# A change to a kernel

A Trainium2 kernel in Tile. Each change is traced through the code before it is run; then its result is given, and at the end why.

## The inputs

From the reference program:

~~~python
D_MODEL = 1024
BATCH = 1
SEQ = 256
DEPTH = 2
GRID_W = 64
CTX_LEN = 256
N_BRANCH = 3
MLA_HEADS = 8
MLA_Q_RANK = 384
MLA_KV_RANK = 256
MLA_NOPE = 64
MLA_ROPE = 32
MLA_V = 64
DIFF_HEADS = 4
DIFF_QK = 64
DIFF_V = 128
RET_HEADS = 4
RET_K = 64
RET_V = 128
RET_CHUNK = 128
BRANCH_W = 512
D_FF = 2816
N_MOD = 9
ROPE_BASE = 10000.0
Q_BLOCK = 128
EPS = 1e-6
PROJ_SIZES = (MLA_Q_RANK, MLA_KV_RANK, MLA_ROPE,
              DIFF_HEADS * 2 * DIFF_QK, DIFF_HEADS * 2 * DIFF_QK, DIFF_HEADS * DIFF_V,
              RET_HEADS * RET_K, RET_HEADS * RET_K, RET_HEADS * RET_V, RET_HEADS * RET_V,
              N_BRANCH * D_MODEL)
PROJ_DIM = sum(PROJ_SIZES)
kernel_name = 'hybrid_mla_diff_retention_trunk'
_drawn_inputs = setup_inputs
def setup_inputs(seed: int = 0) -> dict:
    key = jax.random.key(seed)
    ks = jax.random.split(key, 26)
    f32 = jnp.float32
    d, nl = D_MODEL, DEPTH
    def nrm(i, shape, scale):
        return jax.random.normal(ks[i], shape, f32) * scale
    def gain(i, shape):
        return 1.0 + 0.02 * jax.random.normal(ks[i], shape, f32)
    base_decay = jnp.log(-jnp.log1p(-jnp.exp2(-5.0 - jnp.arange(RET_HEADS, dtype=f32))))
    return {
        'x': nrm(0, (BATCH, SEQ, d), 1.0),
        'c': nrm(1, (BATCH, d), 1.0),
        'ctx': nrm(2, (BATCH, CTX_LEN, d), 1.0),
        'c_ctx': nrm(3, (d,), 1.0),
        'ada_w': nrm(4, (nl, d, N_MOD * d), 0.5 * d ** -0.5),
        'ada_b': nrm(5, (nl, N_MOD * d), 0.02),
        'norm_gain': gain(6, (nl, 3, d)),
        'ffn1_w1': nrm(7, (nl, d, D_FF), d ** -0.5),
        'ffn1_w3': nrm(8, (nl, d, D_FF), d ** -0.5),
        'ffn1_w2': nrm(9, (nl, D_FF, d), D_FF ** -0.5),
        'ffn2_w1': nrm(10, (nl, d, D_FF), d ** -0.5),
        'ffn2_w3': nrm(11, (nl, d, D_FF), d ** -0.5),
        'ffn2_w2': nrm(12, (nl, D_FF, d), D_FF ** -0.5),
        'w_in': nrm(13, (nl, d, PROJ_DIM), d ** -0.5),
        'mla_q_norm': gain(14, (nl, MLA_Q_RANK)),
        'mla_w_qb': nrm(15, (nl, MLA_Q_RANK, MLA_HEADS * (MLA_NOPE + MLA_ROPE)), MLA_Q_RANK ** -0.5),
        'mla_kv_norm': gain(16, (nl, MLA_KV_RANK)),
        'mla_w_kvb': nrm(17, (nl, MLA_KV_RANK, MLA_HEADS * (MLA_NOPE + MLA_V)), MLA_KV_RANK ** -0.5),
        'diff_lambda': nrm(18, (nl, 4, DIFF_QK), 0.1),
        'diff_norm': gain(19, (nl, DIFF_V)),
        'ret_decay': base_decay + 0.05 * jax.random.normal(ks[20], (nl, 2, RET_HEADS), f32),
        'ret_norm': gain(21, (nl, RET_V)),
        'w_branch': nrm(22, (nl, N_BRANCH, BRANCH_W, d), BRANCH_W ** -0.5),
        'w_out': nrm(23, (nl, d, d), d ** -0.5),
        'final_norm': gain(24, (d,)),
    }
def setup_inputs(seed=0):
    import zlib
    import numpy as np
    out = dict(_drawn_inputs(seed))
    spreads = {}
    factors = {'norm_gain': 5.802,
     'mla_q_norm': 8.0,
     'mla_kv_norm': 8.0,
     'diff_norm': 54.358,
     'ret_norm': 8.0,
     'final_norm': 8.084}
    for name, (base, spread) in spreads.items():
        noise = np.random.default_rng([zlib.crc32(name.encode()), seed]).standard_normal(out[name].shape)
        drawn = base * np.exp(spread * noise) if base else spread * noise
        out[name] = jnp.asarray(drawn.astype(out[name].dtype))
    for name, factor in factors.items():
        out[name] = (out[name] * factor).astype(out[name].dtype)
    return out
~~~

## The kernel

This version passes the check below. Parts that the changes do not touch are left out, as marked.

~~~python
import heapq
import math
from collections import deque
from contextlib import ExitStack, nullcontext
import numpy as np
import concourse.bacc as bacc
import concourse.bass as bass
import concourse.tile as tile
from concourse import bass_utils, mybir
F32 = mybir.dt.float32
F32R = mybir.dt.float32r
BF16 = mybir.dt.bfloat16
AF = mybir.ActivationFunctionType
ALU = mybir.AluOpType
AX = mybir.AxisListType
ET = mybir.EngineType
D = 1024
KD = 8
SEQ = 256
CTX = 256
T = SEQ + CTX
DEPTH = 2
DFF = 2816
NFF = DFF // 128
FF_GROUPS = ((0, 8), (8, 15), (15, 22))
NMOD = 9
EPS = 1e-6
STRASSEN = ((1, 0),)
ST_GROUPS = ((0, 6), (6, 12), (12, 16), (16, 22))
GRID_W = 64
ROPE_BASE = 10000.0
RET_ORDER = [*range(0, 16), *range(32, 48), *range(16, 32), *range(48, 64)]
BW = 512
MLA_SCALE = 96 ** -0.5
GAP_DIFF = (1200, 1500)
GAP_RET = 6000
GAP_MLA = 2600
SLACK_DIFF = 2500
SLACK_MLA = 1500
LAG = (1500, 3000)
WARMTH = (5, 6, 7)
STEP = 700
WARM = 8
PIECE = 256
HOLD = 4
EST = 1.2
DEEP = (2, 2, 2)
AT = (1, 3)
KEEP = (2, 1, 1, 4, 2, 4, 2)
HOOK = (2.2, 0.9)
ALL = slice(0, 128)
HX = slice(0, SEQ)
HC = slice(SEQ, T)
SM_GAIN = 0
SM_ADAB = 24
SM_QN = SM_ADAB + 72
SM_KVN = SM_QN + 3
SM_DN = SM_KVN + 2
SM_RN = SM_DN + 1
SM_DEC = SM_RN + 1
SM_LAM = SM_DEC + 8
SM_FIN = SM_LAM + 256
SM_W = SM_FIN + 8
FM_DIFF_Q, FM_DIFF_K, FM_RET_Q, FM_RET_K, FM_RET_G, FM_P0, FM_P1, FM_GATE = 0, 4, 8, 10, 12, 16, 19, 21
N_FM = 45
CB_ID = 0
CB_SEL = 128
CB_DC, CB_DS, CB_RC, CB_RS, CB_MC, CB_MS = (136 + 256 * i for i in range(6))
CB_POS = 136 + 256 * 6
CB_W = CB_POS + 8
class Builder:
    TAGS = {"sq": ("a", 2, T), "mod": ("a", 2, T), "silu": ("b", 2, T), "th": ("b", 2, T), "on": ("b", 2, T),
            "gg": ("c", 3, T), "PT": ("c", 3, T), "junk": ("c", 3, T), "P": ("p", 4, T), "acc": ("acc", 2, T), "tail": ("b", 2, T), "s1": ("a", 2, T), "sw": ("a", 2, T), "sv": ("kc", 1, T), "su": ("b", 2, T),
            "kctx": ("kc", 1, T), "krope": ("kc", 1, T), "diag": ("diag", 2, 128), "zr": ("d", 2, SEQ),
            "kd": ("d", 2, SEQ), "rt": ("e", 2, SEQ), "state": ("e", 2, SEQ),
            "lamj": ("diag", 2, 128)}
    def __init__(self, ctx, tc, a):
        self.tc, self.nc, self.a = tc, tc.nc, a
        mk = lambda name, bufs, **kw: ctx.enter_context(tc.tile_pool(name=name, bufs=bufs, **kw))
# ... lines 80 to 87 left out
        self.ps_mm = mk("ps_mm", 3, space=bass.MemoryType.PSUM)
        self.ps_s = mk("ps_s", 2, space=bass.MemoryType.PSUM)
        self.ps_t = mk("ps_t", 2, space=bass.MemoryType.PSUM)
        self.ps_o = mk("ps_o", 1, space=bass.MemoryType.PSUM)
        self.dp = mk("dp", 2, space=bass.MemoryType.DRAM)
        self.clock = {"pe": 0.0, "dve": 0.0, "act": 0.0}
        self.events = []
        self.seq = 0
        self.busy = False
        self.fillq = deque()
        self.adaq = iter(())
        self.owed = 0.0
    def tick(self, ns):
        self.clock["pe"] += ns
        if self.busy:
            return
        while self.events and self.events[0][0] <= self.clock["pe"]:
            self.fire()
    def fire(self):
        t, _, fn = heapq.heappop(self.events)
        self.clock["pe"] = max(self.clock["pe"], t)
        self.busy = True
        fn()
        self.busy = False
    def at(self, t, fn):
        heapq.heappush(self.events, (max(t, self.clock["pe"]), self.seq, fn))
        self.seq += 1
    def est(self, eng, ns, after):
        self.clock[eng] = max(self.clock[eng], after) + ns * EST + 60
        return self.clock[eng]
    def fill_step(self):
        while self.fillq:
            if next(self.fillq[0], self) is self:
                self.fillq.popleft()
            else:
                return True
        return False
    def advance(self):
        if self.events and self.events[0][0] <= self.clock["pe"]:
            self.fire()
        elif not self.fill_step():
            if not self.events:
                return False
            self.fire()
        return True
    def until(self, cond):
        while not cond():
            if not self.advance():
                raise RuntimeError("nothing left to do")
    def until_t(self, t):
        while self.clock["pe"] < t:
            if not (self.events and self.events[0][0] <= t) and not self.fillq:
                self.clock["pe"] = t
                return
            self.advance()
    def drain(self, fills=False):
        while self.events or (fills and self.fillq):
            self.advance()
    def gap(self, ns):
        t = self.clock["pe"] + ns
        while self.clock["pe"] < t and self.fill_step():
            pass
    def pair(self, name, dt=F32R, pool=None):
        return (pool or self.qkv).tile([128, 2, T], dt, tag="pair", name=name)
    def mm_bank(self):
        return self.ps_mm.tile([128, T], F32, tag="mm", name="mm")
    def s_bank(self):
        return self.ps_s.tile([128, T], F32, tag="s", name="s")
    def t_bank(self):
        return self.ps_t.tile([128, T], F32, tag="t", name="t")
    def o_bank(self):
        return self.ps_o.tile([128, T], F32, tag="o", name="o")
    def tmp(self, name, dt=F32):
        tag, bufs, w = self.TAGS[name]
        return self.tp.tile([128, w * (2 if dt == BF16 else 1)], dt, tag=tag, name=name, bufs=bufs)
    def small(self, w, tag, bufs=3):
        return self.sp.tile([128, w], F32, tag=tag, name=tag, bufs=bufs)
    def unit(self, src, n=1024, big=False, pool=False):
        nc = self.nc
        raw = self.rawp.tile([128, 1024], F32, tag="raw", name="raw")
        nc.sync.dma_start(raw[:, :n], src)
        if big:
            hi, lo = (self.qkv.tile([128, 1024], F32R, tag="pair", name="wx") for _ in range(2))
        else:
            hi, lo = (self.wp.tile([128, 1024], F32R, tag=g, name=g) for g in ("whi", "wlo"))
# ... lines 173 to 179 left out
    def mm(self, out, lhsT, rhs, start=True, stop=True, **kw):
        self.nc.tensor.matmul(out, lhsT=lhsT, rhs=rhs, start=start, stop=stop, **kw)
        return max(214.0, out.shape[-1] * 1.67)
    def mm3(self, out, sh, sl, mh, ml, start, stop, **kw):
        nc = self.nc
        nc.tensor.matmul(out, lhsT=sl, rhs=mh, start=start, stop=False, **kw)
        nc.tensor.matmul(out, lhsT=sh, rhs=ml, start=False, stop=False, **kw)
        nc.tensor.matmul(out, lhsT=sh, rhs=mh, start=False, stop=stop, **kw)
        return 3 * max(107.0, out.shape[-1] * 0.422)
    def gemm(self, out, w, acts, cols, m=128, off=0):
        hi, lo = w
        nk = len(acts)
        c = 0.0
        for k, p in enumerate(acts):
            ws = slice(off + k * m, off + (k + 1) * m)
            c += self.mm3(out[:, cols], hi[:, ws], lo[:, ws], p[:, 0, cols], p[:, 1, cols], k == 0, k == nk - 1)
            if k % 2 == 1 or k == nk - 1:
                self.tick(c)
                c = 0.0
                yield
    def run(self, g):
        for _ in g:
            pass
    def consts(self):
        nc, a, cp = self.nc, self.a, self.cp
        cb = cp.tile([128, CB_W], F32, name="cb")
        self.cb = cb
        self.ident = cb[:, CB_ID:CB_ID + 128]
        self.ones = cp.tile([128, 128], F32, name="ones")
        nc.vector.memset(self.ones, 1.0)
        nc.scalar.activation(self.small(1, "lut", 1), self.ones[:, 0:1], AF.Silu)
        self.ct = cp.tile([128, KD, 2], F32, name="ct")
        nc.scalar.dma_start(self.ct, a["ct"])
        self.sm = [cp.tile([128, SM_W], F32, name=f"sm{l}") for l in range(DEPTH)]
        self.neghalf = cp.tile([128, 4], F32, name="neghalf")
        nc.gpsimd.memset(self.neghalf, -0.5)
        self.mods = [cp.tile([128, 2, NMOD, KD], F32, name=f"mods{l}") for l in range(DEPTH)]
        self.gs = [cp.tile([128, 2, 3, KD], F32, name=f"gs{l}") for l in range(DEPTH)]
    def load_x(self):
        self.xT = []
        for k in range(KD):
            t = self.xp.tile([128, T], F32, tag="x", name="x")
            self.nc.sync.dma_start(t, self.a["xc"][k])
            self.xT.append(t)
        self.nc.sync.dma_start(self.cb[:, 0:CB_DC], self.a["consts"][:, 0:CB_DC])
        self.nc.sync.dma_start(self.sm[0], self.a["smalls"][0])
    def late_consts(self):
        nc, a = self.nc, self.a
        nc.sync.dma_start(self.cb[:, CB_DC:], a["consts"][:, CB_DC:])
        for l in range(1, DEPTH):
            nc.sync.dma_start(self.sm[l], a["smalls"][l])
    def cond(self, queue):
        nc = self.nc
        out = []
        for s in range(2):
            t = self.qkv.tile([128, 1024], F32, tag="pair", name="cond")
            queue.dma_start(t, self.a["cvec"][s].to_broadcast([128, 1024]))
            nc.scalar.activation(t, t, AF.Silu)
            out.append(t)
        return out
    def ada_dot(self, l, m, k, raw, cond, streams):
        junk = self.tmp("junk", BF16)
        for s in streams:
            self.nc.vector.scalar_tensor_tensor(out=junk, in0=raw, scalar=1.0, in1=cond[s], op0=ALU.mult, op1=ALU.mult,
                                                accum_out=self.mods[l][:, s, m, k:k + 1])
    def ada(self, l, mods, cond):
        nc, a = self.nc, self.a
        M, sm = self.mods[l], self.sm[l]
        self.araw = [self.qkv.tile([128, 1024], F32, tag="pair", name="araw") for _ in range(2)]
        for m in mods:
            ns = (0,) if l == DEPTH - 1 and m > 4 else (0, 1)
            for k in range(KD):
                raw = self.araw[k % 2]
                nc.sync.dma_start(raw, a["ada"][l, m, k])
                self.ada_dot(l, m, k, raw, cond, ns)
                if k < KD - 1:
                    yield len(ns)
            for s in ns:
                d = M[:, s, m, :]
                nc.vector.tensor_tensor(out=d, in0=d, in1=sm[:, SM_ADAB + m * KD:SM_ADAB + (m + 1) * KD], op=ALU.add)
                if m in (1, 4, 7):
                    j = m // 3
                    nc.vector.scalar_tensor_tensor(out=self.gs[l][:, s, j, :], in0=d, scalar=1.0,
                                                   in1=sm[:, SM_GAIN + j * KD:SM_GAIN + (j + 1) * KD],
                                                   op0=ALU.add, op1=ALU.mult)
                elif m in (2, 5, 8):
                    nc.vector.tensor_scalar_mul(d, d, 0.5)
            yield len(ns)
    def hook(self, n):
        self.owed += 2 * n
        while self.owed > 0:
            d = next(self.adaq, None)
            if d is None:
                self.owed = 0.0
                return
            self.owed -= d
    def sumsq(self, acc, chunk, cols, first, tail=None):
        nc = self.nc
        if tail is not None:
            nc.scalar.activation(tail[:, cols], chunk[:, cols], AF.Square)
        elif first:
            nc.scalar.activation(acc[:, cols], chunk[:, cols], AF.Square)
        else:
            sq = self.tmp("sq")
            nc.scalar.activation(sq[:, cols], chunk[:, cols], AF.Square)
            nc.vector.tensor_tensor(out=acc[:, cols], in0=acc[:, cols], in1=sq[:, cols], op=ALU.add)
    def rstd(self, sums, n, scale, tag):
        nc = self.nc
        ms = self.small(4, "ms")
        nc.vector.tensor_scalar(out=ms[:, :n], in0=sums, scalar1=scale, scalar2=EPS, op0=ALU.mult, op1=ALU.add)
        r = self.small(4, tag)
        nc.gpsimd.tensor_tensor(out=r[:, :n], in0=ms[:, :n], in1=self.neghalf[:, :n], op=ALU.pow)
        return r
    def spread(self, R, r, n):
        c = 0.0
        for b in range(n):
            c += self.mm(R[:, b * 128:(b + 1) * 128], r[:, b:b + 1].to_broadcast([128, 128]), self.ident)
        return c
    def norm_chain(self, acc, nfeat, cols, apply, lag=1300, tail=None, warm=None):
        nc = self.nc
        n = (cols.stop - cols.start) // 128
        def busy(i):
            if warm:
                o = self.o_bank()
                for _ in range(warm[i]):
                    self.mm(o[:, 0:128], self.ones, self.ident)
# ... lines 306 to 320 left out
        def bcast(r):
            R = self.t_bank()
            self.tick(self.spread(R, r, n))
            busy(2)
            apply(R)
        self.at(self.clock["pe"] + lag, sums)
    def modulate(self, out, chunk, R, gs, sh, cols, keep=None):
        nc = self.nc
        n = cols.stop - cols.start
# ... lines 330 to 340 left out
    def split(self, out, src, cols):
        nc = self.nc
        hi, lo = out[:, 0, cols], out[:, 1, cols]
        nc.scalar.copy(hi, src[:, cols])
        nc.vector.tensor_tensor(out=lo, in0=src[:, cols], in1=hi.bitcast(F32), op=ALU.subtract)
    def start_norm(self, l, j, acc, s, cols, tail, stash=False):
        if s == 0:
            self.hn = [self.pair("h", pool=self.hp) for _ in range(KD)]
            self.hready = [0, 0]
            self.stash = [self.pair("stash", F32) for _ in range(KD // 2)] if stash else None
        def apply(R):
            def one(k):
                self.modulate(self.hn[k], self.xT[k], R, self.gs[l][:, s, j, k:k + 1],
                              self.mods[l][:, s, 3 * j, k:k + 1], cols,
                              self.stash[k // 2][:, k % 2, cols] if stash else None)
                self.hready[s] = k + 1
                if k + 1 < KD:
                    self.at(self.clock["pe"] + STEP, lambda: one(k + 1))
            one(0)
        self.norm_chain(acc, D, cols, apply, LAG[s], tail, WARMTH if (l, j) == (DEPTH - 1, 2) else None)
    def out_phase(self, getw, acts, l, gm, halves, acc, after, pre, each=None, begin=0):
        nc = self.nc
        cols = slice(halves[0][1].start, halves[-1][1].stop)
        ns = 3 if len(halves) == 2 and after else 0
        tail = self.tmp("tail") if acc is not None else None
        def evac(c, ps, s, hc):
            nc.vector.scalar_tensor_tensor(out=self.xT[c][:, hc], in0=ps[:, hc], scalar=self.mods[l][:, s, gm, c:c + 1],
                                           in1=self.xT[c][:, hc], op0=ALU.mult, op1=ALU.add)
            if acc is not None:
                self.sumsq(acc, self.xT[c], hc, c == 0, tail if c == KD - 1 else None)
            if each is not None:
                each(c)
# ... lines 373 to 406 left out
    def first_units(self, srcs):
        got = []
        def pre(i):
            if i == 0:
                got.extend(self.unit(x, big=True) for x in srcs[:2])
            else:
                got.extend(self.unit(x) for x in srcs[2:])
        return got, pre
    def ff_evac(self, pa, pb, cols):
        nc = self.nc
        t = self.tmp("silu")
        nc.scalar.activation(t[:, cols], pa[:, cols], AF.Silu)
        gg = self.tmp("gg")
        nc.vector.tensor_tensor(out=gg[:, cols], in0=t[:, cols], in1=pb[:, cols], op=ALU.mult)
        gt = self.pair("g")
        self.split(gt, gg, cols)
        return gt
    def ff_units(self, l, i):
        return [self.a["w13"][l, i, f, j] for f in range(2) for j in range(2)]
    def token_forms(self, l, j):
        nc = self.nc
        M = self.mods[l]
        X, C = M[:, 0, 3 * j, :], M[:, 1, 3 * j, :]
# ... lines 430 to 433 left out
        add = nc.vector.scalar_tensor_tensor
        at = lambda k, cols: self.stash[k // 2][:, k % 2, cols]
        def cut(out, q, cols, sign):
            src = self.stash[q][:, :, cols]
            hi, lo = (out[:, i, :].rearrange("p (k t) -> p k t", k=2) for i in range(2))
            nc.scalar.activation(hi, src, AF.Copy, scale=sign)
            add(out=lo, in0=src, scalar=sign, in1=hi.bitcast(F32), op0=ALU.mult, op1=ALU.subtract)
# ... lines 441 to 452 left out
        def third():
            for q in range(2):
                cut(n3[q], q, HC, 1.0)
        def fourth():
            for k in range(4):
                add(out=at(k, HX), in0=at(k, HX), scalar=X[:, k + 4:k + 5], in1=at(k + 4, HX),
                    op0=ALU.add, op1=ALU.add)
            for q in range(2):
                cut(n4[q], q, HX, -1.0)
        h = self.hn
        plain = lambda k0, cols: [(h[k0 + k][:, 0, cols], h[k0 + k][:, 1, cols]) for k in range(4)]
        form = lambda t: [tuple(t[k // 2][:, i, (k % 2) * SEQ:(k % 2 + 1) * SEQ] for i in range(2)) for k in range(4)]
        return {"b11": plain(0, HX), "b21": plain(4, HX), "b22": plain(4, HC), "n1": plain(0, HC),
                "n2": form(n2), "n3": form(n3), "n4": form(n4)}, third, fourth
    def product(self, out, w, acts, start, stop):
        hi, lo = w
        for j in range(2):
            o = out[:, j * SEQ:(j + 1) * SEQ]
            c = 0.0
            for k, (mh, ml) in enumerate(acts):
                ws = slice(j * 512 + k * 128, j * 512 + (k + 1) * 128)
                c += self.mm3(o, hi[:, ws], lo[:, ws], mh, ml, start and j + k == 0, k == 3, skip_group_check=True)
            self.clock["pe"] += c
    def ff_sevens(self, l, i, banks, halves, gm):
        nc, a, j = self.nc, self.a, STRASSEN.index((l, i))
        W = a["w13p"][j]
        npair = NFF // 2
        add = nc.vector.tensor_tensor
        neg = nc.vector.scalar_tensor_tensor
        width = lambda gi: 128 * (ST_GROUPS[gi][1] - ST_GROUPS[gi][0])
        steps, loads = [], []
        after = {f1 // 2 - 1: gi for gi, (f0, f1) in enumerate(ST_GROUPS[:-1])}
        steps.append((1, "p1"))
        for p in range(1, npair):
            steps += [(p, k) for k in ("p2", "p6", "p5", "p7")]
            if p + 1 < npair:
                steps.append((p + 1, "p1"))
            steps += [(p, "p4"), (p, "p3")]
            if p in after:
                steps += [(after[p], c) for c in range(KD)]
        need = {"p1": "r0", "p2": "r1", "p6": "n", "p7": "s3", "p4": "r3"}
        for p, k in steps:
            if not isinstance(k, str):
                src = a["w2m"][j, k] if p == len(ST_GROUPS) - 2 else a["w2s"][j, p, k]
                loads.append(((p, k), src, None, width(p)))
            elif k in need:
                b = {"r0": (0, None), "r1": (1, None), "n": (2, 3), "s3": (0, 2), "r3": (3, None)}[need[k]]
                loads.append(((p, need[k]), W[p, b[0]], None if b[1] is None else W[p, b[1]], 1024))
        loads = deque(loads)
        free = deque(self.rawp.tile([128, 1024], F32, tag="raw", name="raw") for _ in range(4))
        extra = 4
        raws, forms, used = {}, {}, {-1, -2}
        state = {"nf": 0, "pre": -1, "extra": 4}
        def topup():
            while loads:
                if not free:
                    if not state["extra"]:
                        return
                    state["extra"] -= 1
                    free.append(self.qkv.tile([128, 1024], F32, tag="pair", name="raw"))
                key, src, plus, n = loads.popleft()
                raws[key] = b = free.popleft()
                nc.sync.dma_start(b[:, :n], src)
                if plus is not None:
                    nc.gpsimd.dma_start(b[:, :n], plus, accum_op=ALU.add)
        def release(key):
            free.append(raws.pop(key))
        def preadd(f):
            if f >= len(steps) or state["pre"] >= f:
                return
            state["pre"] = f
            p, k = steps[f]
            if k == "p6":
                add(out=raws[p, "r0"], in0=raws[p, "r0"], in1=raws[p, "n"], op=ALU.add)
            elif k == "p3":
                add(out=raws[p, "r1"], in0=raws[p, "r1"], in1=raws[p, "r0"], op=ALU.add)
                release((p, "r0"))
        def casts(most=4):
            new = []
            while len(used) < most and state["nf"] < len(steps):
                if new:
                    subs(new)
                    new = []
                f = state["nf"]
                state["nf"] += 1
                p, k = steps[f]
                preadd(f)
                key = (p, {"p1": "r0", "p2": "r1", "p6": "r0", "p5": "n", "p7": "s3", "p4": "r3", "p3": "r1"}.get(k, k))
                n = 1024 if isinstance(k, str) else width(p)
                hi, lo = (self.wp.tile([128, 1024], F32R, tag=g, name=g) for g in ("whi", "wlo"))
                nc.scalar.copy(hi[:, :n], raws[key][:, :n])
                forms[f] = hi, lo
                used.add(f)
                new.append((f, key, n))
            return new
        def subs(new):
            for f, key, n in new:
                hi, lo = forms[f]
                add(out=lo[:, :n], in0=raws[key][:, :n], in1=hi[:, :n].bitcast(F32), op=ALU.subtract)
                if steps[f][1] not in ("p1", "p2", "p6"):
                    release(key)
            preadd(state["nf"])
            topup()
        pend = [None]
        t = {}
        gts = []
        groups = [None] * len(ST_GROUPS)
        outs = {}
        topup()
        subs(casts())
        B, third, fourth = self.token_forms(l, 2 * i)
        used.clear()
        used.update((0, 1))
        gg = []
        for b in range(2):
            u = self.tmp("silu")
            nc.scalar.activation(u, banks[2 * b], AF.Silu)
            gg.append(self.tmp("gg"))
            add(out=gg[b], in0=u, in1=banks[2 * b + 1], op=ALU.mult)
            subs(casts(3 + b))
        gts += [self.pair("g") for _ in gg]
        def first_tiles():
            for g, v in zip(gts, gg):
                self.split(g, v, slice(0, T))
        between = {0: third, 1: fourth, 5: first_tiles}
        for f, (p, k) in enumerate(steps):
            act0 = dve0 = gate = None
            done = [f]
            w = forms.pop(f)
            if k == "p1":
                t[p] = d = {"q1": self.mm_bank()}
                self.product(d["q1"], w, B["b11"], True, False)
                d["s1"] = self.tmp("s1")
                act0 = lambda: nc.scalar.copy(d["s1"], d["q1"])
            elif k == "p2":
                d = t[p]
                d["g"] = [self.pair("g") for _ in range(2)]
# ... lines 590 to 593 left out
                gate = d["s1"], d["g"][0], HX, False
            elif k == "p6":
                d = t[p]
                self.product(d["q1"], w, B["n2"], False, False)
# ... lines 598 to 629 left out
            else:
# ... lines 631 to 637 left out
                def evac(c):
                    for s, hc in halves:
                        neg(out=self.xT[c][:, hc], in0=outs[c][:, hc], scalar=self.mods[l][:, s, gm, c:c + 1],
                            in1=self.xT[c][:, hc], op0=ALU.mult, op1=ALU.add)
                if k == 0:
                    run(0, w, range(ng - 2))
                    w0, done = w, []
                elif k == 1:
                    run(1, w, range(ng - 2))
                    run(0, w0, range(ng - 2, ng))
# ... lines 648 to 661 left out
            if gate:
                u, v = gate[0][:, 0:SEQ], gate[0][:, SEQ:T]
                hi, lo = gate[1][:, 0, gate[2]], gate[1][:, 1, gate[2]]
                silu = lambda: nc.scalar.activation(u, u, AF.Silu)
                mul = lambda: add(out=u, in0=u, in1=v, op=ALU.mult)
            if gate and gate[3]:
                silu()
            new = casts()
            if gate and not gate[3]:
                silu()
            if gate and gate[3]:
                mul()
            subs(new)
            if gate and not gate[3]:
                mul()
            if gate:
                nc.scalar.copy(hi, u)
                pend[0] = lambda lo=lo, u=u, hi=hi: add(out=lo, in0=u, in1=hi.bitcast(F32), op=ALU.subtract)
            if f in between:
                between[f]()
        if pend[0]:
            pend[0]()
        return gts
    def gated(self, f, gt, cols):
        nc = self.nc
        u, v = f[:, 0:SEQ], f[:, SEQ:T]
        nc.scalar.activation(u, u, AF.Silu)
        nc.vector.tensor_tensor(out=u, in0=u, in1=v, op=ALU.mult)
        hi, lo = gt[:, 0, cols], gt[:, 1, cols]
        nc.scalar.copy(hi, u)
        nc.vector.tensor_tensor(out=lo, in0=u, in1=hi.bitcast(F32), op=ALU.subtract)
    def ffn(self, l, i, halves, first, acc, after, pre, begun=None, each=None):
        nc, a = self.nc, self.a
        cols = slice(halves[0][1].start, halves[-1][1].stop)
        gm = 2 if i == 0 else 8
        start = []
        if begun is None:
            banks = [self.mm_bank(), self.s_bank(), self.mm_bank(), self.s_bank()]
            for s, hc in halves:
                h = self.hn
                for k in range(KD):
# ... lines 703 to 708 left out
                    self.tick(c)
            if (l, i) not in STRASSEN:
                start = [self.ff_evac(banks[2 * f], banks[2 * f + 1], cols) for f in range(2)]
            self.hook(3)
        else:
            start = begun
        if (l, i) in STRASSEN:
            with self.tc.manual_schedule(engines={ET.DVE, ET.Activation, ET.SP, ET.Pool}):
                gts = self.ff_sevens(l, i, banks, halves, gm)
            w2 = a["w2t"][STRASSEN.index((l, i))]
            self.out_phase(lambda c: self.unit(w2[c], 768), gts, l, gm, halves, acc, after, pre, each, 2)
            return
        h = self.hn
        for gi, (f0, f1) in enumerate(FF_GROUPS):
            gts = start
            start = []
            for f in range(f0 + len(gts), f1):
                with self.tc.issue_after(self.last_act) if gi == 0 and f < HOLD and begun is None else nullcontext():
                    wa = self.unit(a["w13"][l, i, f, 0])
# ... lines 728 to 738 left out
    def startup(self):
        nc, a = self.nc, self.a
        l = 0
        M, sm = self.mods[0], self.sm[0]
# ... lines 743 to 749 left out
        def busy(n, w=128):
            for _ in range(n):
                self.mm(banks[0][:, 0:w], self.ones, wz[:, 0:w])
# ... lines 753 to 761 left out
        R = self.t_bank()
        self.hn = h = [self.pair("h", pool=self.hp) for _ in range(KD)]
        raws = {}
        def load(k):
            raw = [self.qkv.tile([128, 4, 256], F32, tag="pair", name="raw1") for _ in range(2)]
            for i in range(2):
                nc.sync.dma_start(raw[i], a["ada0"][k, i])
            raws[k] = raw, self.unit(a["wst"][k], 768, pool=True)
        def rows(k, keep=0):
            for j in range(KD):
                if j == 4:
                    busy(keep)
                g = slice(32 * (j % 4), 32 * (j % 4) + 32)
                nc.tensor.matmul(mp[g, 0:256], lhsT=cw[:, j, :], rhs=raws[k][0][j // 4][:, j % 4, :], start=j < 4,
                                 stop=j >= 4)
            t = self.tmp("zr")
            nc.scalar.copy(t, mp[:, 0:256])
            return t
        def cols(k, t):
            o = mp[:, 256 + 4 * k:260 + 4 * k].rearrange("p (m c) -> p m c", m=2)
            for m in range(2):
                self.mm(o[:, m, :], t[:, m * 128:(m + 1) * 128], self.cb[:, CB_SEL:CB_SEL + 2])
            for m in range(2):
                nc.vector.tensor_scalar(out=M[:, :, m, k], in0=o[:, m, :], scalar1=sm[:, SM_ADAB + m * KD + k:SM_ADAB + m * KD + k + 1],
                                        scalar2=None, op0=ALU.add)
            nc.vector.tensor_scalar(out=self.gs[0][:, :, 0, k], in0=M[:, :, 1, k], scalar1=1.0,
                                    scalar2=sm[:, SM_GAIN + k:SM_GAIN + k + 1], op0=ALU.add, op1=ALU.mult)
# ... lines 789 to 814 left out
        cond = self.cond(nc.sync)
        self.adaq = self.ada(0, range(2, NMOD), cond)
        return [self.ff_evac(banks[2 * f], banks[2 * f + 1], slice(0, T)) for f in range(3)]
    def ret_tables(self, l):
        nc = self.nc
        sm = self.sm[l]
        lg = self.sp.tile([128, 8], F32, tag="lg", name="lg", bufs=1)
        nc.scalar.activation(lg, sm[:, SM_DEC:SM_DEC + 8], AF.Exp)
        nc.vector.tensor_scalar_mul(lg, lg, -1.0)
        dec = self.sp.tile([128, 4, 4, 2], F32, tag="dec", name="dec", bufs=1)
# ... lines 825 to 833 left out
    def ret_masks(self):
        nc, a = self.nc, self.a
        M = [self.pair("mask", F32) for _ in range(2)]
        rf, rb = (self.rawp.tile([128, 1024], F32, tag="raw", name="rel") for _ in range(2))
# ... lines 838 to 866 left out
    def rope(self, dst, ps, r, half, cos, sin, ncols, scale=1.0):
        nc = self.nc
        z = self.tmp("zr")
        nc.scalar.activation(z[r], ps[r, HX], AF.Copy, scale=scale)
        if ncols > SEQ:
            nc.scalar.activation(dst[r, HC], ps[r, HC], AF.Copy, scale=scale)
        t = self.tmp("rt")
        nc.vector.stream_shuffle(out=t[r], in_=z[r], mask=[i ^ half for i in range(32)])
        nc.vector.tensor_tensor(out=t[r], in0=t[r], in1=self.cb[r, sin:sin + SEQ], op=ALU.mult)
        nc.vector.tensor_tensor(out=z[r], in0=z[r], in1=self.cb[r, cos:cos + SEQ], op=ALU.mult)
        nc.vector.tensor_tensor(out=dst[r, HX], in0=z[r], in1=t[r], op=ALU.add)
    def fm_proj(self, l, u, h, ncols):
        w = self.unit(self.a["win"][l, u])
        ps = self.mm_bank()
        yield from self.gemm(ps, w, h, slice(0, ncols))
        return ps
    def v_proj(self, l, j, h, halves, first=None):
        nc = self.nc
        out = [self.pair("v", F32) for _ in range(2)]
# ... lines 886 to 912 left out
    def diff_proj(self, l, h, nq):
        self.dqk = []
        for hd in range(4):
            qk = self.pair("dqk", F32)
            for i, (base, n) in enumerate(((FM_DIFF_Q, nq), (FM_DIFF_K, T))):
                ps = yield from self.fm_proj(l, base + hd, h, n)
                self.rope(qk[:, i, :], ps, ALL, 16, CB_DC, CB_DS, n)
            self.dqk.append(qk)
# ... lines 921 to 924 left out
        def kctx(qk, c):
            def go():
                tk = self.t_bank()
                for b in range(2):
                    nc.tensor.transpose(tk[:, b * 128:(b + 1) * 128], qk[:, 1, SEQ + b * 128:SEQ + (b + 1) * 128],
                                        self.ident)
                self.tick(214)
                kv = self.kctx.rearrange("p (b f) -> p b f", b=2)[:, :, c * 128:(c + 1) * 128]
                nc.scalar.copy(kv, tk[:, 0:256].rearrange("p (b f) -> p b f", b=2))
            return go
# ... lines 935 to 951 left out
    def score_banks(self, w):
        if w == SEQ:
            b = self.s_bank()
            return [b[:, 0:SEQ], b[:, SEQ:T]], b
        return [self.s_bank(), self.s_bank()], None
    def score_wait(self, w, slack):
        n = 1 if w == SEQ else 2
        self.until_t(max(self.sfree[:n]) - slack)
        self.sfree = self.sfree[n:]
    def softmax(self, S, both, w, P, s):
        nc = self.nc
        nm = self.small(2, "nm", 4)
# ... lines 964 to 991 left out
    def back(self, src, nqb):
        nc = self.nc
        yt = self.t_bank()
        for b in range(nqb):
            nc.tensor.transpose(yt[:, b * 128:(b + 1) * 128], src[:, b * 128:(b + 1) * 128], self.ident)
        self.tick(nqb * 118)
        return yt
    def row_norm(self, on, ss, nqb):
        nc = self.nc
        r = self.rstd(ss[:, :nqb], nqb, 1.0 / 128, "rr4")
        o3 = on[:, :nqb * 128].rearrange("p (q f) -> p q f", f=128)
        nc.vector.tensor_tensor(out=o3, in0=o3,
                                in1=r[:, :nqb].rearrange("p (q f) -> p q f", f=1).to_broadcast([128, nqb, 128]),
                                op=ALU.mult)
    def diff_attn(self, l, nqb, gap):
# ... lines 1007 to 1014 left out
        def prep(hd):
# ... lines 1016 to 1018 left out
            ks = [self.xp.tile([128, T], F32R, tag="x", name="ks") for _ in range(4)]
# ... lines 1020 to 1030 left out
        def unit(hd, qb, st):
# ... lines 1032 to 1035 left out
            S = [self.s_bank()[:, :w] for _ in range(2)]
            P = [self.tmp("P"), self.tmp("P")]
# ... lines 1038 to 1052 left out
            def tr():
                pt, t = self.transp(P[0], nk, 0)
                left[0] -= 1
                self.at(t, lambda: pv(pt))
# ... lines 1057 to 1077 left out
            def fin(on):
                w = nqb * 128
                yt = self.back(on, nqb)
                yp = self.pair("y")
                hi, lo = yp[:, 0, :w], yp[:, 1, :w]
                nc.scalar.activation(hi, yt[:, :w], AF.Copy, scale=self.pgain[:, 0:1])
                nc.vector.scalar_tensor_tensor(out=lo, in0=yt[:, :w], scalar=self.pgain[:, 0:1], in1=hi.bitcast(F32),
                                               op0=ALU.mult, op1=ALU.subtract)
                y[hd] = yp
# ... lines 1087 to 1104 left out
    def ret_attn(self, l, nqb, gap):
# ... lines 1106 to 1109 left out
        def unit(hd):
# ... lines 1111 to 1115 left out
            A = []
# ... lines 1117 to 1122 left out
            for st in range(nqb // 2):
                t0 = st * SEQ
                S = self.s_bank()
# ... lines 1126 to 1175 left out
            def fin(on):
                yt = self.back(on, nqb)
                yf = self.tmp("gg")
                nc.vector.scalar_tensor_tensor(out=yf[:, :w], in0=yt[:, :w], scalar=self.pgain[:, 1:2],
                                               in1=self.rg[c][:, hd % 2, :w], op0=ALU.mult, op1=ALU.mult)
                yp = self.pair("y")
                self.split(yp, yf, slice(0, w))
                y[hd] = yp
                left[0] -= 1
# ... lines 1185 to 1194 left out
        nc, sm = self.nc, self.sm[l]
        acc = self.tmp("acc")
        raws = []
# ... lines 1198 to 1205 left out
        def apply(R):
            pn = [self.pair("pn") for _ in raws]
            for i, z in enumerate(raws):
                self.modulate(pn[i], z, R, sm[:, gcol + i:gcol + i + 1], None, slice(0, n))
            self.pn[j] = pn
        self.norm_chain(acc, 128 * nch, slice(0, n), apply, 2500)
    def mla_p1(self, l, h, nq):
        yield from self.mla_norm(l, h, 0, FM_P1, T, 2, SM_KVN)
    def mla_p0(self, l, h, nq):
        yield from self.mla_norm(l, h, 1, FM_P0, nq, 3, SM_QN)
        w = self.unit(self.a["wkr"][l], 768)
        ps = self.mm_bank()
        yield from self.gemm(ps[0:96, :], w, h, slice(0, T), m=96)
        self.krope = kr = self.tmp("krope")
        self.rope(kr, ps, slice(64, 96), 8, CB_MC, CB_MS, T)
# ... lines 1221 to 1223 left out
        p1 = self.pn[0]
# ... lines 1225 to 1237 left out
    def mla_rope(self, l, nq):
        self.qrope = self.pair("qrope", F32)
        for c in range(2):
            w = self.unit(self.a["wqr"][l, c], 384)
            ps = self.mm_bank()
            yield from self.gemm(ps, w, self.pn[1], slice(0, nq))
            self.rope(self.qrope[:, c, :], ps, ALL, 8, CB_MC, CB_MS, nq, MLA_SCALE)
# ... lines 1245 to 1262 left out
        def done():
            self.mqk[pr] = qk
        self.at(self.clock["pe"] + 2500, done)
    def mla_attn(self, l, h, nq, nqb, gap):
# ... lines 1267 to 1270 left out
        def unit(pr, qb, st):
# ... lines 1272 to 1276 left out
            P = [self.tmp("P"), self.tmp("P")]
# ... lines 1278 to 1291 left out
            def tr():
                pts = []
                for i in range(2):
                    pt, t = self.transp(P[i], nk, 1 - i)
                    pts.append(pt)
                left[0] -= 1
                self.at(t, lambda: pv(pts))
# ... lines 1299 to 1336 left out
    def gate(self, l, u, h, nq, out):
        w = self.unit(self.a["win"][l, FM_GATE + u])
        pg = self.mm_bank()
        yield from self.gemm(pg, w, h, slice(0, nq))
        self.nc.scalar.activation(out, pg[:, 0:nq], AF.Tanh, scale=0.5)
    def gates(self, l, br, h, nq, cs):
        for c in cs:
            if c % 2 == 0:
                self.th.append(self.pair("gate", F32))
            yield from self.gate(l, br * KD + c, h, nq, self.th[c // 2][:, c % 2, 0:nq])
    def merge(self, l, br, y, h, nq, first):
        nc, a = self.nc, self.a
        cols = slice(0, nq)
        last = h is None
# ... lines 1351 to 1354 left out
        for c in range(KD):
# ... lines 1356 to 1364 left out
            if first:
                self.acc[c] = self.xp.tile([128, T], F32, tag="x", name="acc")
# ... lines 1367 to 1377 left out
    def mixer(self, l, nq, first, spill, acc, after, pre):
        nc, a = self.nc, self.a
        nqb = nq // 128
        halves = ((0, HX), (1, HC))
        self.dv = self.v_proj(l, 0, None, halves, first)
        h = self.hn
        for k in range(KD):
            nc.gpsimd.dma_start(spill[k][:, 0:nq], self.xT[k][:, 0:nq])
        with self.tc.issue_after(self.last_act):
            self.lam(l, 0.8 - 0.6 * math.exp(-0.3 * l))
        self.run(self.diff_proj(l, h, nq))
        self.rv = self.v_proj(l, 1, h, ((None, slice(0, T)),))
        self.drain()
        with self.tc.issue_after(self.last_act):
            self.ret_tables(l)
        self.pn = [None, None]
        self.fillq.append(self.ret_proj(l, h, nq))
        self.fillq.append(self.mla_p1(l, h, nq))
        ydiff = self.diff_attn(l, nqb, GAP_DIFF[l])
        self.fillq.append(self.merge(l, 1, ydiff, h, nq, True))
        self.until(lambda: len(self.fillq) <= 1)
        self.drain()
        yret = self.ret_attn(l, nqb, GAP_RET)
        self.fillq.append(self.merge(l, 2, yret, h, nq, False))
        self.run(self.mla_p0(l, h, nq))
        self.until(lambda: self.pn[1] is not None)
        self.until(lambda: len(self.fillq) <= 1)
        self.mla_v(l)
        self.run(self.mla_rope(l, nq))
        self.mqk = {}
        self.run(self.mla_heads(l, nq, 0))
        self.drain(True)
        self.th = []
        ymla = self.mla_attn(l, h, nq, nqb, GAP_MLA)
        self.drain(True)
        self.run(self.merge(l, 0, ymla, None, nq, False))
        self.xT = []
        for k in range(KD):
            t = self.xp.tile([128, T], F32, tag="x", name="x")
            nc.gpsimd.dma_start(t[:, 0:nq], spill[k][:, 0:nq])
            self.xT.append(t)
        self.out_phase(lambda c: self.unit(a["wout"][l, c]), self.hacc, l, 5, halves if nq == T else halves[:1],
                       acc, after, pre)
    def turn_out(self, c):
        nc = self.nc
        if c % 4 == 0:
            self.ot = [self.s_bank() if c else self.t_bank() for b in range(2)]
            self.outs = getattr(self, "outs", []) + [self.ot]
        xg = self.tmp("zr")
        nc.vector.tensor_scalar_mul(xg, self.xT[c][:, HX], self.sm[0][:, SM_FIN + c:SM_FIN + c + 1])
        def go(ot=self.ot):
            for b in range(2):
                nc.tensor.transpose(ot[b][:, (c % 4) * 128:(c % 4 + 1) * 128], xg[:, b * 128:(b + 1) * 128], self.ident)
            self.tick(236)
        self.at(self.clock["pe"] + (3400 if c < KD - 1 else 1200), go)
    def finish(self, acc, tail):
        nc = self.nc
        st = self.o_bank()
        for b in range(2):
            ts = slice(b * 128, (b + 1) * 128)
            self.mm(st[:, b:b + 1], acc[:, ts], self.ones[:, 0:1], True, False)
            self.mm(st[:, b:b + 1], tail[:, ts], self.ones[:, 0:1], False, True)
        r = self.rstd(st[:, :2], 2, 1.0 / D, "rstd")
        self.drain()
        for b in range(2):
            o = self.qkv.tile([128, D], F32, tag="pair", name="fin")
# ... lines 1444 to 1447 left out
    def build(self):
        nc, a = self.nc, self.a
        both = ((0, HX), (1, HC))
        self.consts()
        self.load_x()
        begun = self.startup()
        self.late_consts()
        spills = [self.dp.tile([KD, 128, T], F32, name=f"spill{l}", tag=f"spill{l}", bufs=1) for l in range(DEPTH)]
        first = None
        for l in range(DEPTH):
            last = l == DEPTH - 1
            halves = both[:1] if last else both
            acc = self.tmp("acc")
            nxt, pre = self.first_units([a["wv"][l, 0, u] for u in range(4)])
            self.ffn(l, 0, both, first, acc, lambda *v: self.start_norm(l, 1, acc, *v), pre, begun)
            begun = None
            self.run(self.adaq)
            acc2 = self.tmp("acc")
            first, pre = self.first_units(self.ff_units(l, 1))
            self.mixer(l, SEQ if last else T, nxt, spills[l], acc2,
                       lambda *v: self.start_norm(l, 2, acc2, *v), pre)
            if not last:
                self.adaq = self.ada(l + 1, range(NMOD), self.cond(nc.scalar))
            acc = self.tmp("acc")
            nxt, pre = (None, None) if last else self.first_units(self.ff_units(l + 1, 0))
            if last:
                self.ffn(l, 1, halves, first, acc, lambda s, hc, tail: self.finish(acc, tail), lambda i: None,
                         each=self.turn_out)
            else:
                self.ffn(l, 1, halves, first, acc, lambda *v: self.start_norm(l + 1, 0, acc, *v, stash=True), pre)
                first = nxt
def _consts():
    f = np.float32
    cb = np.zeros((128, CB_W), f)
    cb[:, CB_ID:CB_ID + 128] = np.eye(128, dtype=f)
# ... lines 1483 to 1486 left out
    def table(d, pos):
        inv = (f(ROPE_BASE) ** (-np.arange(0, d, 2, dtype=f) / f(d))).astype(f)
        ang = (pos.astype(f)[:, None] * inv[None, :]).astype(f)
        c, s = np.cos(ang).T, np.sin(ang).T
        return np.concatenate([c, c]), np.concatenate([-s, s])
# ... lines 1492 to 1516 left out
def _cols(w, n):
    k, m = w.shape[-2] // 128, w.shape[-1] // n
    lead = w.shape[:-2]
    w = w.reshape(lead + (k, 128, m, n))
    nl = len(lead)
    return np.ascontiguousarray(w.transpose(tuple(range(nl)) + (nl + 2, nl + 1, nl, nl + 3))).reshape(lead + (m, 128, k * n))
def _fm(v):
    return np.ascontiguousarray(np.swapaxes(v.reshape(v.shape[:-1] + (v.shape[-1] // 128, 128)), -1, -2))
def _layout(i):
    L = DEPTH
# ... lines 1527 to 1572 left out
    sm = []
# ... lines 1574 to 1583 left out
def kernel(**inputs):
# ... lines 1585 to 1588 left out
    for n, v in g.items():
        v = np.ascontiguousarray(v)
        arrays[f"in_{n}"] = v
        a[n] = nc.dram_tensor(f"in_{n}", v.shape, mybir.dt.from_np(v.dtype), kind="ExternalInput").ap()
    a["out"] = nc.dram_tensor("out_0", (2, 128, D), F32, kind="ExternalOutput").ap()
# ... lines 1594 to 1601 left out
~~~

## The check

Each version is built for the chip and then run in the instruction-level simulator with its race detector on. The run must end, and the outputs must be finite and agree with the reference within bounds. A version can fail by a data race, a semaphore race, a deadlock, NaN or inf, wrong values, a read of memory that it has not written, or a refusal by the build. The simulator fills memory that was never written with NaN and refuses most reads of bytes that still belong to an earlier tile. Tile gives a tile its slot at its first write; tiles of one tag take their slots in the order in which the code first writes them, while other ready work may be reordered; a deadlock over slots is found when the kernel is built.

## Change 1, to the kernel above

~~~diff
--- before.py
+++ after.py
@@ -25,7 +25,8 @@
 FF_GROUPS = ((0, 8), (8, 15), (15, 22))
 NMOD = 9
 EPS = 1e-6
-STRASSEN = ((1, 0),)
+STRASSEN = ((0, 1), (1, 0))
+DOTS = {(0, 1): ((0, 1, 2), ()), (1, 0): ((3, 4), (5, 6, 7))}
 ST_GROUPS = ((0, 6), (6, 12), (12, 16), (16, 22))
 GRID_W = 64
 ROPE_BASE = 10000.0
@@ -97,6 +98,7 @@
         self.fillq = deque()
         self.adaq = iter(())
         self.owed = 0.0
+        self.second = {}
     def tick(self, ns):
         self.clock["pe"] += ns
         if self.busy:
@@ -242,9 +244,43 @@
         for s in streams:
             self.nc.vector.scalar_tensor_tensor(out=junk, in0=raw, scalar=1.0, in1=cond[s], op0=ALU.mult, op1=ALU.mult,
                                                 accum_out=self.mods[l][:, s, m, k:k + 1])
+    def cond_halves(self, queue):
+        out = []
+        for s in range(2):
+            ts = [self.tmp("P") for _ in range(2)]
+            for i, t in enumerate(ts):
+                queue.dma_start(t, self.a["cvec"][s, :, i * T:(i + 1) * T].to_broadcast([128, T]))
+                self.nc.scalar.activation(t, t, AF.Silu)
+            out.append(ts)
+        return out
+    def half_dots(self, l, m, k, raw, streams):
+        M, nc = self.mods[l], self.nc
+        if k == 0:
+            self.second[m] = self.small(2 * KD, "ah", 2)
+        for s in streams:
+            for i, o in ((0, M[:, s, m, k:k + 1]), (1, self.second[m][:, s * KD + k:s * KD + k + 1])):
+                junk = self.tmp("junk", BF16)
+                nc.vector.scalar_tensor_tensor(out=junk[:, :T], in0=raw[:, i * T:(i + 1) * T], scalar=1.0, in1=self.halves[s][i],
+                                               op0=ALU.mult, op1=ALU.mult, accum_out=o)
+        if k == KD - 1:
+            for s in streams:
+                d = M[:, s, m, :]
+                nc.vector.tensor_tensor(out=d, in0=d, in1=self.second[m][:, s * KD:(s + 1) * KD], op=ALU.add)
+            self.ada_end(l, m, streams)
+    def ada_end(self, l, m, ns):
+        nc, M, sm = self.nc, self.mods[l], self.sm[l]
+        for s in ns:
+            d = M[:, s, m, :]
+            nc.vector.tensor_tensor(out=d, in0=d, in1=sm[:, SM_ADAB + m * KD:SM_ADAB + (m + 1) * KD], op=ALU.add)
+            if m in (1, 4, 7):
+                j = m // 3
+                nc.vector.scalar_tensor_tensor(out=self.gs[l][:, s, j, :], in0=d, scalar=1.0,
+                                               in1=sm[:, SM_GAIN + j * KD:SM_GAIN + (j + 1) * KD],
+                                               op0=ALU.add, op1=ALU.mult)
+            elif m in (2, 5, 8):
+                nc.vector.tensor_scalar_mul(d, d, 0.5)
     def ada(self, l, mods, cond):
         nc, a = self.nc, self.a
-        M, sm = self.mods[l], self.sm[l]
         self.araw = [self.qkv.tile([128, 1024], F32, tag="pair", name="araw") for _ in range(2)]
         for m in mods:
             ns = (0,) if l == DEPTH - 1 and m > 4 else (0, 1)
@@ -254,16 +290,7 @@
                 self.ada_dot(l, m, k, raw, cond, ns)
                 if k < KD - 1:
                     yield len(ns)
-            for s in ns:
-                d = M[:, s, m, :]
-                nc.vector.tensor_tensor(out=d, in0=d, in1=sm[:, SM_ADAB + m * KD:SM_ADAB + (m + 1) * KD], op=ALU.add)
-                if m in (1, 4, 7):
-                    j = m // 3
-                    nc.vector.scalar_tensor_tensor(out=self.gs[l][:, s, j, :], in0=d, scalar=1.0,
-                                                   in1=sm[:, SM_GAIN + j * KD:SM_GAIN + (j + 1) * KD],
-                                                   op0=ALU.add, op1=ALU.mult)
-                elif m in (2, 5, 8):
-                    nc.vector.tensor_scalar_mul(d, d, 0.5)
+            self.ada_end(l, m, ns)
             yield len(ns)
     def hook(self, n):
         self.owed += 2 * n
@@ -498,7 +525,29 @@
             elif k in need:
                 b = {"r0": (0, None), "r1": (1, None), "n": (2, 3), "s3": (0, 2), "r3": (3, None)}[need[k]]
                 loads.append(((p, need[k]), W[p, b[0]], None if b[1] is None else W[p, b[1]], 1024))
+        plain = [deque(), deque()]
+        for m in DOTS[l, i][0]:
+            plain[0].extend((m, k, (0, 1)) for k in range(KD))
+        for m in DOTS[l, i][1]:
+            plain[1].extend((m, k, (0,)) for k in range(KD))
+        forms_at = [n for n, (p, k) in enumerate(steps) if not isinstance(k, str)]
+        pairs_at = [n for n, (p, k) in enumerate(steps) if k in ("p5", "p4", "p1") and p > 1]
+        where = {}
+        for at, q in ((forms_at, plain[0]), (pairs_at, plain[1])):
+            q = list(q)
+            for n, d in enumerate(q):
+                where[at[n * len(at) // len(q)]] = d
+        both, loads = loads, []
+        f = 0
+        for n, (p, k) in enumerate(steps):
+            if not isinstance(k, str) or k in need:
+                loads.append(both[f])
+                f += 1
+            if n in where:
+                loads.append((where[n], a["ada"][1, where[n][0], where[n][1]], None, 1024))
         loads = deque(loads)
+        waiting = deque(where[n] for n in sorted(where))
+        due = [0]
         free = deque(self.rawp.tile([128, 1024], F32, tag="raw", name="raw") for _ in range(4))
         extra = 4
         raws, forms, used = {}, {}, {-1, -2}
@@ -552,6 +601,12 @@
                 if steps[f][1] not in ("p1", "p2", "p6"):
                     release(key)
             preadd(state["nf"])
+            due[0] += sum(f in where for f, _, _ in new)
+            if due[0] and waiting[0] in raws:
+                due[0] -= 1
+                d = waiting.popleft()
+                self.half_dots(1, *d[:2], raws[d], d[2])
+                release(d)
             topup()
         pend = [None]
         t = {}
@@ -681,6 +736,11 @@
                 between[f]()
         if pend[0]:
             pend[0]()
+        while waiting:
+            d = waiting.popleft()
+            self.half_dots(1, *d[:2], raws[d], d[2])
+            release(d)
+            topup()
         return gts
     def gated(self, f, gt, cols):
         nc = self.nc
@@ -1465,9 +1525,11 @@
             acc2 = self.tmp("acc")
             first, pre = self.first_units(self.ff_units(l, 1))
             self.mixer(l, SEQ if last else T, nxt, spills[l], acc2,
-                       lambda *v: self.start_norm(l, 2, acc2, *v), pre)
-            if not last:
-                self.adaq = self.ada(l + 1, range(NMOD), self.cond(nc.scalar))
+                       lambda *v: self.start_norm(l, 2, acc2, *v, stash=not last), pre)
+            if last:
+                self.adaq = self.ada(l, (8,), self.cond(nc.scalar))
+            else:
+                self.halves = self.cond_halves(nc.scalar)
             acc = self.tmp("acc")
             nxt, pre = (None, None) if last else self.first_units(self.ff_units(l + 1, 0))
             if last:
~~~

### Trace

1. The diff in order.
 - `STRASSEN` gains (0,1), so index 0 is now (0,1) and index 1 is (1,0). `DOTS` names the layer-1 modulations per phase.
 - `self.second = {}` is added.
 - `cond_halves` fills four `P` tiles (tag "p", 4 bufs, [128,512] F32).
 - `half_dots` uses `junk` (tag "c") and a new `sp` tag "ah" ([128,16], 2 bufs).
 - `ada_end` is the old tail of `ada`.
 - `ff_sevens` interleaves `ada` loads with the weight loads over the same 8 raw buffers, then dots and releases them.
 - `build` sets `stash=not last`. `ada(l, (8,))` is set up before the last ffn, and `cond_halves` replaces `cond` in layer 0.

2. Does (0,1) have what `ff_sevens` needs? `token_forms(l, 2 * i)` gives j = 2 and reads `self.stash` and `self.hn`. `start_norm(0, 2, ..., stash=True)` creates both. The scalars are mods 6 of layer 0, which are finished by the time `self.run(self.adaq)` after ffn(0,0) returns. `gm` is 8, also finished by then. The host arrays `w13p`, `w2m`, `w2s`, `w2t` come from `_layout`, whose lines are left out. No hunk alters them and the index is taken from `STRASSEN`, so nothing printed contradicts two entries.

3. Steps. There are 11 pairs, and pair 0 is the first tiles. Step 0 is (1,p1), pair 1 is 1-7, pair 2 is 8-14, forms are 15-22, pairs 3-5 are 23-43, forms 44-51, pairs 6-7 are 52-65, forms 66-73, and pairs 8-10 are 74-93. `forms_at` has 24 entries. `pairs_at` has 27: 5, 10, 12, 13, 25, 27, 28, 32 and so on. For (0,1), 24 dots land on 24 forms. For (1,0), 16 dots take form indices 0,1,3,4,6,7,..., and 24 dots take pair indices n + n//8. The two position sets are disjoint, so no dot is overwritten in `where`.

4. Could a weight be cast before its load was queued, or a dot fill the buffers? Take (1,0) with 8 buffers.
 - The first `topup` queues r0_1, r1_1, n_1, s3_1, r0_2, D5, r3_1, r1_2. Cast 3 frees n_1 and n_2 arrives. Cast 4 frees s3_1 and D10 arrives.
 - Cast 5 makes `due` 1. D5 is in `raws`, is dotted and freed, and s3_2 arrives.
 - Cast 6 frees r3_1 and, through `preadd(7)`, r0_1; r0_3 and D12 arrive. Cast 7 frees r1_1 and r3_2 arrives.
 - The `preadd` for step 9 finds n_2 present. Cast 10 frees n_2 and D10. Casts 11-14 bring in w0 to w3, D15, D16 and D18.

5. Middle and late trips. At cast 22 the buffers hold r0_3, r1_3, n_3, D25, s3_3, r0_4, D27, r3_3, which covers `preadd(24)`. Cast 25 frees n_3 and D25, and cast 28 frees r3_3, r0_3 and D28. Pair 4 repeats this: before cast 37 r0_5, r1_5, n_5, D39, s3_5, r0_6, D41, r3_5 are held. For (0,1), before cast 15, r0_3, w0, D15, w1, D16, w2, D17, w3 are held; by cast 19 r1_3 is queued. `casts` calls `subs` per form, so `due` rises by one and falls by one. No `KeyError` and no queue stall appears, and the closing `while waiting` finds nothing.

6. Is a raw buffer overwritten while a dot reads it? `release(d)` precedes `topup()` in program order, after the dot's `scalar_tensor_tensor` reads. The buffer stays the same tile, so Tile's access history orders the next `nc.sync.dma_start(b[:, :n], src)` behind those reads. The Trainium skill's DMA page demands a completion wait for dependent data, and Tile generates that for the dot's read.

7. Slots of "ah". In (1,0), m=5 is opened at step 5 and closed at 32; m=3 runs 15-46; m=6 runs 35-61; m=4 runs 48-72; m=7 opens at 64. At most two are live, which is the 2 bufs. In (0,1) the three run one after another. Streams (0,) leave columns 8-15 unwritten, and the final add reads only `s * KD` for s in `streams`, so no unwritten byte is read.

8. Slots of "c". Two `gg` tiles live until `first_tiles` after step 5, and D5 asks for two `junk` tiles before that. The third slot serves them in turn, both written by VectorE, because slots come from the free pool. That leaves no cycle.

9. Slots of "p". All four are taken by `cond_halves` and last read in ffn(1,0). The next `P` writes come in mixer(1), later in program order. No printed ffn line uses "p".

10. Operands. `cvec[s]` broadcasts to [128,1024], so `[s, :, i*T:(i+1)*T]` is [1,512] and fits. The dots read F32 SBUF, write bf16 junk and an F32 accumulator column, the same instruction form as `ada_dot`. Growth is 128 data bytes per partition for "ah"; the pool totals are left out.

11. Order of modulations. Mods 0, 1, 2 end at step 73 of (0,1), before `start_norm(1, 0)` and before `gm` 2. Mods 3, 4 and 5-7 end inside (1,0), before mixer(1). `ada_end` reads `sm[1]`, loaded by `late_consts`.

12. Is m=8 finished before ffn(1,1) scales with it? It has 8 yields of 1. `hook(3)` takes six, leaving k=6 and then k=7 with `ada_end`. The remaining hook calls are in left-out lines. The earlier code needed in-loop hooks to finish m=2 inside ffn(0,0), where `begun` skips `hook(3)`. Group 0 here has six further tiles, and two yields suffice.

13. "pair" pressure. The old code held two `cond` and two `araw` pairs through most of ffn(0,1). That phase now lacks them, while stash moves one phase earlier. In ffn(1,1) the four return without a stash. The pool size is left out, but no printed line shows a shortage.

14. Weighing. No fault follows from printed lines. The riskiest new access is the dot's reuse of weight buffers, closed by `waiting[0] in raws` and `release(d)` before `topup()`. Remaining doubt sits in the hidden hooks, the hidden layout and the slot counts. The forecast is a pass.

Verdict before the run: it passes the check (chance of passing: 77 in 100).

### Result

The version passed the check. It also gave the right result on a Trainium2 chip.

## Why change 1 passed

A near version read memory that it had not written, or went out of bounds:

~~~text
RuntimeError: Attempt to read data for sbuf tensor mods1_107 (id: 14) accessed memory that's partially uninitialized
~~~

From that version to this one:

~~~diff
--- before.py
+++ after.py
@@ -99,4 +99,5 @@
         self.adaq = iter(())
         self.owed = 0.0
+        self.second = {}
     def tick(self, ns):
         self.clock["pe"] += ns
@@ -256,7 +257,7 @@
         M, nc = self.mods[l], self.nc
         if k == 0:
-            self.second = self.small(2 * KD, "ah", 2)
+            self.second[m] = self.small(2 * KD, "ah", 2)
         for s in streams:
-            for i, o in ((0, M[:, s, m, k:k + 1]), (1, self.second[:, s * KD + k:s * KD + k + 1])):
+            for i, o in ((0, M[:, s, m, k:k + 1]), (1, self.second[m][:, s * KD + k:s * KD + k + 1])):
                 junk = self.tmp("junk", BF16)
                 nc.vector.scalar_tensor_tensor(out=junk[:, :T], in0=raw[:, i * T:(i + 1) * T], scalar=1.0, in1=self.halves[s][i],
@@ -265,5 +266,5 @@
             for s in streams:
                 d = M[:, s, m, :]
-                nc.vector.tensor_tensor(out=d, in0=d, in1=self.second[:, s * KD:(s + 1) * KD], op=ALU.add)
+                nc.vector.tensor_tensor(out=d, in0=d, in1=self.second[m][:, s * KD:(s + 1) * KD], op=ALU.add)
             self.ada_end(l, m, streams)
     def ada_end(self, l, m, ns):
@@ -531,5 +532,5 @@
             plain[1].extend((m, k, (0,)) for k in range(KD))
         forms_at = [n for n, (p, k) in enumerate(steps) if not isinstance(k, str)]
-        pairs_at = [n for n, (p, k) in enumerate(steps) if k in ("p5", "p4") and p > 1]
+        pairs_at = [n for n, (p, k) in enumerate(steps) if k in ("p5", "p4", "p1") and p > 1]
         where = {}
         for at, q in ((forms_at, plain[0]), (pairs_at, plain[1])):
~~~

The weak place is `where[at[n * len(at) // len(q)]] = d`: a dictionary keeps one dot per step, so a list of places shorter than the list of dots loses work silently. This rule comes from the code.

In phase (1,0), `plain[1]` holds 24 dots, for modulations 5, 6 and 7. With `"p5", "p4", "p1"`, `pairs_at` has 27 entries, the index is n + n//8, and no two dots share a step. The 16 form dots use other steps.

The near version took only `"p5", "p4"`, which gives 18 places. Index n*18//24 puts n = 0 and 1, 4 and 5, and so on at one step. Six dots vanish: k = 0 and k = 4 of each modulation. Their `M[:, s, m, k:k + 1]` columns are never written, yet the k = 7 trip reads all of `d = M[:, s, m, :]`. That fits `mods1` "partially uninitialized". The message names no instruction; likely it is the add for m = 5, at step 35.

`self.second[m]` guards separately. Modulation 5 spans steps 5 to 32 and modulation 3 spans 15 to 46, so a single `self.second` would be replaced halfway. That repair alone was not run.

The trace in hindsight. Step 3 decided it: it counted 27 places for 24 dots, derived "n + n//8" and saw that no dot is overwritten. Step 7 closed the other risk, at most two "ah" tiles live.

Step 4 is false in one detail: "Casts 11-14 bring in w0 to w3". Cast 10 frees n_2 and D10, and its `topup` queues D13 and w0. Casts 11-14 free six buffers, for D15, w1, D16, w2, w3 and D18.

Step 13 is also wrong that "stash moves one phase earlier". The line with `start_norm(l + 1, 0, acc, *v, stash=True)` is unchanged, so (1,0) keeps its stash and `stash=not last` adds a second one for (0,1).

Steps 2, 12 and 13 rested partly on left-out lines: `_layout`, the further hook calls, and the "pair" pool size. The pass settles these doubts for this build, and the chip also gave the right result.

To carry over. When a change spreads work items over steps through a dictionary keyed by a scaled index, count places against items in each phase, since fewer places drop items silently. Where two such sequences interleave, check that their partial results do not share one attribute.
